# A change to a kernel

A Trainium2 kernel in raw Bass. Each change is traced through the code before it is run; then its result is given, and at the end why.

## The inputs

From the reference program:

~~~python
D_MODEL = 1024
BATCH = 1
SEQ = 512
DEPTH = 2
GRID_W = 64
HEAD_DIM = 64
QBLK = 128
EPS = 1e-6
NEG_INF = -1e30
ROPE_THETA = 10000.0
A_HEADS = 4
A_WIN_R = 8
A_WIN_C = 16
A_COL_BLK = 16
A_KEY_COLS = 32
B_HEADS = 4
B_KV_HEADS = 2
B_WINDOW = 128
T5_BUCKETS = 32
T5_MAX_DIST = 128
C_HEADS = 4
C_KV_HEADS = 2
D_HEADS = 4
D_Q_LORA = 256
D_KV_LORA = 128
D_NOPE = 64
D_ROPE = 32
D_V = 64
N_BRANCH = 4
BRANCH_W = 256
D_FF = ((8 * D_MODEL + 3 * 256 - 1) // (3 * 256)) * 256
A_W = A_HEADS * HEAD_DIM
B_QW = B_HEADS * HEAD_DIM
B_KVW = B_KV_HEADS * HEAD_DIM
C_QW = C_HEADS * HEAD_DIM
C_KVW = C_KV_HEADS * HEAD_DIM
IN_SPLITS = (A_W, A_W, A_W, B_QW, B_KVW, B_KVW, C_QW, C_KVW, C_KVW,
             D_Q_LORA, D_KV_LORA, D_ROPE, N_BRANCH * D_MODEL)
IN_WIDTH = sum(IN_SPLITS)
kernel_name = 'hybrid_gated_encoder_block'
_drawn_inputs = setup_inputs
def setup_inputs(seed: int = 0) -> dict:
    key = jax.random.key(seed)
    ks = jax.random.split(key, 20)
    f32 = jnp.float32
    def nrm(k, shape, scale):
        return jax.random.normal(k, shape, f32) * scale
    def gain(k, shape):
        return 1.0 + 0.05 * jax.random.normal(k, shape, f32)
    return {
        'x': nrm(ks[0], (BATCH, SEQ, D_MODEL), 1.0),
        'w_in': nrm(ks[1], (DEPTH, D_MODEL, IN_WIDTH), D_MODEL ** -0.5),
        'a_rpb': nrm(ks[2], (DEPTH, A_HEADS, 2 * A_WIN_R - 1, 2 * A_WIN_C - 1), 0.5),
        'b_sink': nrm(ks[3], (DEPTH, B_HEADS), 1.0),
        't5_bias': nrm(ks[4], (T5_BUCKETS, B_HEADS), 0.5),
        'c_q_norm': gain(ks[5], (DEPTH, HEAD_DIM)),
        'c_k_norm': gain(ks[6], (DEPTH, HEAD_DIM)),
        'd_q_norm': gain(ks[7], (DEPTH, D_Q_LORA)),
        'd_kv_norm': gain(ks[8], (DEPTH, D_KV_LORA)),
        'd_w_q_up': nrm(ks[9], (DEPTH, D_Q_LORA, D_HEADS * (D_NOPE + D_ROPE)), D_Q_LORA ** -0.5),
        'd_w_kv_up': nrm(ks[10], (DEPTH, D_KV_LORA, D_HEADS * (D_NOPE + D_V)), D_KV_LORA ** -0.5),
        'w_branch': nrm(ks[11], (DEPTH, N_BRANCH, BRANCH_W, D_MODEL), BRANCH_W ** -0.5),
        'w_out': nrm(ks[12], (DEPTH, D_MODEL, D_MODEL), D_MODEL ** -0.5),
        'ln_pre_mix': gain(ks[13], (DEPTH, D_MODEL)),
        'ln_post_mix': gain(ks[14], (DEPTH, D_MODEL)),
        'ln_pre_ffn': gain(ks[15], (DEPTH, D_MODEL)),
        'ln_post_ffn': gain(ks[16], (DEPTH, D_MODEL)),
        'ffn_w_gu': nrm(ks[17], (DEPTH, D_MODEL, 2 * D_FF), D_MODEL ** -0.5),
        'ffn_w_down': nrm(ks[18], (DEPTH, D_FF, D_MODEL), D_FF ** -0.5),
    }
def setup_inputs(seed=0):
    import zlib
    import numpy as np
    out = dict(_drawn_inputs(seed))
    spreads = {}
    factors = {'b_sink': 8.0, 'c_q_norm': 3.47, 'c_k_norm': 3.959, 'd_q_norm': 2.903}
    for name, (base, spread) in spreads.items():
        noise = np.random.default_rng([zlib.crc32(name.encode()), seed]).standard_normal(out[name].shape)
        drawn = base * np.exp(spread * noise) if base else spread * noise
        out[name] = __import__('jax').numpy.asarray(drawn.astype(out[name].dtype))
    for name, factor in factors.items():
        out[name] = (out[name] * factor).astype(out[name].dtype)
    return out
~~~

## The kernel

This version passes the check below. Parts that the changes do not touch are left out, as marked.

~~~python
from contextlib import ExitStack
import numpy as np
import concourse.bass as bass
from concourse import mybir
ALU = mybir.AluOpType
ACT = mybir.ActivationFunctionType
AX = mybir.AxisListType
F32 = mybir.dt.float32
F32R = mybir.dt.float32r
I32 = mybir.dt.int32
P = 128
DM = 1024
KD = DM // P
S = 512
NT = S // P
L = 2
HD = 64
GRID_W, ROWS = 64, 8
# ... lines 19 to 24 left out
BR = "DABC"
W_IN_AT = dict(Aq=0, Ak=256, Av=512, Bq=768, Bkv=1024, Cq=1280, Ckv=1536, Dlat=1792, gates=2208)
N_LAT = W_IN_AT["gates"] - W_IN_AT["Dlat"]
PIECES = []
for _b in BR:
    PIECES += dict(D=[("Dlat0", 4 * N_LAT), ("Dlat1", 4 * N_LAT), ("gateD0", 2048), ("Dup", 1280), ("gateD1", 2048)],
                   A=[("Aq", 2048), ("Ak", 2048), ("Av", 2048)], B=[("Bq", 2048), ("Bkv", 2048), ("Cq", 2048), ("Ckv", 2048)], C=[])[_b]
# ... lines 32 to 46 left out
for _b in BR:
# ... lines 48 to 54 left out
SCORES = {b: [(2 * j + i, t) for j in range(2) for t in range(NT) for i in range(2)] for b in BR}
WORK = []
for _b in BR:
    WORK += dict(D=["Dlat0", "Dlat1", "Dlat2"] + [f"Dq{t}" for t in range(NT)] + [f"Dkv{t}" for t in range(NT)],
                 A=["Aq0", "Aq1", "Ak0", "Ak1", "Av0", "Av1"], B=["Bq0", "Bq1", "Bk", "Bv", "Cq0", "Cq1", "Ckv0", "Ckv1"], C=[])[_b]
# ... lines 60 to 70 stand in the diff
N_TURN = len(TURN)
MIX_DVE, FFN_DVE = 3, 5
N_X = MIX_DVE + KD
LAG = 2
AHEAD = 3
# ... lines 76 to 78 left out
for _b in BR:
    SPLIT += dict(D=[("latent", c) for c in range(3)] + [("V", "D", t) for t in range(NT)]
                  + [(x, h) for h in range(4) for x in ("Dq", "Dk")],
                  A=["Aq0", "Aq1", "Ak0", "Ak1"] + [("V", "A", t) for t in range(NT)],
                  B=["Bq0", "Bq1", "Bk"] + [("V", x, t) for x in "BC" for t in range(NT)],
                  C=[("C", c) for c in range(3)])[_b]
# ... lines 85 to 94 left out
N_COPY = len(COPY)
FEATURE = ["Aq0", "Aq1", "Ak0", "Ak1", "Bq0", "Bq1", "Bk", "Bv"]
STEPS = 3 * KD
BRANCH_STEPS = KD * STEPS
GATE_BEFORE = dict(D=[24, 48, 48, 78, 80, 83, 85, 88, 90, 93, 95, 98], A=[0], B=[0], C=[0])
# ... lines 100 to 109 stand in the diff
    assert points[-1] == end, (b, points[-1], end)
    return [start] + points
GATE_POINTS = {b: gate_points(b) for b in BR}
def gate_point(b, h, n):
# ... lines 114 to 119 stand in the diff
    before, now = GATE_POINTS[b][point:point + 2]
    return [(BR[i // KD], i % KD) for i in range(before // STEPS, now // STEPS)]
def banded(b):
    return b in "AB"
def window(b, t):
    return range(max(0, t - 1), min(NT, t + 2)) if banded(b) else range(NT)
# ... lines 126 to 143 left out
def at(l, per_layer, n):
    return l * per_layer + n
def view(ap, dims):
    return bass.AP(tensor=ap.tensor, offset=ap.offset, ap=[list(ap.ap[0])] + [list(d) for d in dims])
def program(nc, stream, x_in, const_in, params_in, rpb_in, t5_in, hot_in, out):
# ... lines 149 to 153 left out
    def sb(name, shape, dt, offset):
        size = 4 * int(np.prod(shape[1:]))
        assert base + offset + size <= nc.sbuf_usable_end, (name, base + offset + size)
        return nc.alloc_sbuf_tensor_at(name, shape, dt, offset=base + offset)
    K = 1024
    x = sb("x", [P, KD, S], F32, 0)
    h_hi = sb("h_hi", [P, KD, S], F32R, 16 * K)
    h_lo = sb("h_lo", [P, KD, S], F32R, 32 * K)
    raw = sb("raw", [P, 2, 2048], F32, 48 * K)
    w_hi = sb("w_hi", [P, 2, 2048], F32R, 64 * K)
    w_lo = sb("w_lo", [P, 2, 2048], F32R, 80 * K)
    Z = 96 * K
    gates_d = sb("gates_d", [P, KD, S], F32, Z)
    gates = sb("gates", [P, KD, S], F32, Z + 16 * K)
    gates_of, merged = dict(D=gates_d, A=gates, B=gates, C=gates), gates_d
    o_hi = sb("o_hi", [P, 2, S], F32R, Z + 32 * K)
    o_lo = sb("o_lo", [P, 2, S], F32R, Z + 36 * K)
    prob = sb("prob", [P, NT, S], F32, Z + 40 * K)
    pt_hi = sb("pt_hi", [P, 2, S], F32R, Z + 48 * K)
    pt_lo = sb("pt_lo", [P, 2, S], F32R, Z + 52 * K)
    yt = sb("yt", [P, 2, S], F32, Z + 52 * K)
    QT, KT = Z + 56 * K, Z + 72 * K
    qa_hi, qa_lo = (sb(f"qa_{n}", [P, 2, S], F32R, QT + o * K) for n, o in (("hi", 0), ("lo", 4)))
    ka_hi, ka_lo = (sb(f"ka_{n}", [P, 2, S], F32R, KT + o * K) for n, o in (("hi", 4), ("lo", 8)))
    kb_hi, kb_lo = (sb(f"kb_{n}", [P, S], F32R, KT + o * K) for n, o in (("hi", 0), ("lo", 2)))
    qd_hi, qd_lo = (sb(f"qd_{n}", [P, 4, S], F32R, QT + o * K) for n, o in (("hi", 0), ("lo", 8)))
    kd_hi, kd_lo = (sb(f"kd_{n}", [P, 4, S], F32R, KT + o * K) for n, o in (("hi", 0), ("lo", 8)))
# ... lines 181 to 201 left out
    V = Z + 88 * K
# ... lines 203 to 214 left out
        return dict(sq=sb(f"sq_{name}", [P, 2, S], F32, offset), sum=sb(f"sum_{name}", [P, S], F32, offset + 4 * K))
# ... lines 216 to 226 left out
    ident, mean = c("ident"), c("mean")
    negmax, sums, recip, esink, maxima = (tiny[:, 8 * i + 76:8 * i + 84] for i in range(5))
# ... lines 229 to 234 left out
    with ExitStack() as ctx:
        def psum(name):
            return ctx.enter_context(nc.psum_tensor(name, [P, 512], F32))
        def sem(name):
            return ctx.enter_context(nc.semaphore(name))
        main = [psum(f"main{i}") for i in range(2)]
        work = [psum(f"work{i}") for i in range(3)]
        turn = [psum(f"turn{i}") for i in range(2)]
        pv = psum("pv")
# ... lines 244 to 253 left out
        turn_done = sem("turn_done")
        pv_done = sem("pv_done")
        hi_done = sem("hi_done")
        lo_done = sem("lo_done")
# ... lines 258 to 264 stand in the diff
        merged_done = sem("merged_done")
        squared = sem("squared")
        kept_done = sem("kept_done")
        recip_done = sem("recip_done")
# ... lines 269 to 298 left out
        def prob_tile(b, h, t):
            if h % 2 == 0:
                return prob[:, t, :]
            if not banded(b):
                return (odd_d if b == "D" else odd_c)[:, t, :]
            a = (0, 256, 640, 1024)[t]
# ... lines 305 to 310 stand in the diff
        block = ctx.enter_context(nc.Block())
        @block.sync
        def _(sp):
            def load(l, n, slot, size):
# ... lines 315 to 337 left out
        def _(pool):
            pool.sem_inc(piece_split, 2)
            pool.sem_inc(x_pool, X0)
            def split(l, n, slot, size, freed):
# ... lines 342 to 347 left out
                for q in range(QUARTERS + 1):
                    if q < QUARTERS:
                        pool.tensor_scalar(w_hi[:, slot, parts[q]], raw[:, slot, parts[q]], 1.0, 0.0, ALU.mult, ALU.add).then_inc(piece_hi, 1)
# ... lines 351 to 371 left out
            for l in range(0, L):
# ... lines 373 to 375 left out
                for d in range(MIX_DVE, KD):
                    pool.wait_ge(scaled, at(l, 2 * KD, d + 1))
                    pool.tensor_tensor(x[:, d, :], x[:, d, :], kept_m[:, d, :], ALU.add).then_inc(x_pool, 1)
# ... lines 379 to 386 left out
                for i, d in enumerate(range(FFN_DVE, KD)):
                    pool.wait_ge(scaled, at(l, 2 * KD, KD + i + 1))
                    pool.tensor_tensor(x[:, d, :], x[:, d, :], kept_h[:, d, :], ALU.add).then_inc(x_pool, 1)
        @block.tensor
        def _(pe):
# ... lines 392 to 403 left out
            def wait_main(l, m):
# ... lines 405 to 407 left out
                pe.wait_ge(gate_scaled if kind == "gate" else y_used, at(l, 4 * KD, KD * BR.index(b) + j + 1))
            def wait_work(l, w):
# ... lines 410 to 413 left out
                if n[0] == "score":
                    pe.wait_ge(max_done if banded(n[1]) else exp_done, at(l, 64, score_number(*n[1:]) + 1))
                elif n in FEATURE:
                    pe.wait_ge(feature_done, at(l, len(FEATURE), FEATURE.index(n) + 1))
                elif n[:3] == "Ckv":
                    wait_split(l, ("V", "C", 2 * int(n[3]) + 1))
                elif n in COPY:
                    pe.wait_ge(copied, at(l, N_COPY, COPY_AT[n] + 1))
                elif n[:3] == "Dkv":
                    wait_split(l, ("V", "D", int(n[3])))
                elif n[:2] == "Av":
                    wait_split(l, ("V", "A", 2 * int(n[2]) + 1))
                else:
                    wait_split(l, n)
            def wait_turn(l, t):
                p = t - 2
                if p < 0:
                    return
                n = TURN[p]
                if n[0] == "stat":
                    pe.wait_ge(factor_done, at(l, 4, NORMS.index(n[1]) + 1))
                elif n[1] == "pre_ffn":
                    pe.wait_ge(ffn_up, at(l, KF, KF + 2))
                elif n == ("spread", "pre_mix"):
# ... lines 438 to 443 stand in the diff
                    wait_split(l, n)
            def mean_square(l, name):
                sc, t = scratch_of[name], TURN_AT[("stat", name)]
                wait_turn(l, t)
                def tile(sq, first, last):
                    for tt in range(NT):
                        mm = pe.matmul(turn[t % 2][:, tt:tt + 1], sq[:, P * tt:P * tt + P], mean,
                                       start=first and tt == 0, stop=last, skip_group_check=True)
                    return mm
                if name == "pre_mix":
                    pe.wait_ge(summed, at(l, 4 * KD - 2, KD))
                    tile(sc["sum"][:, :], True, True).then_inc(turn_done, 1)
                elif name == "pre_ffn":
                    pe.wait_ge(summed, at(l, 4 * KD - 2, 3 * KD - 1))
                    tile(sc["sum"][:, :], True, True).then_inc(turn_done, 1)
                else:
                    pe.wait_ge(summed, at(l, 4 * KD - 2, 2 * KD - 1 if name == "post_mix" else 4 * KD - 2))
                    tile(sc["sum"][:, :], True, False)
                    pe.wait_ge(squared, at(l, 4 * KD, KD * (NORMS.index(name) + 1)))
                    tile(sc["sq"][:, 1, :], False, True).then_inc(turn_done, 1)
            def spread(l, name):
                t = TURN_AT[("spread", name)]
                wait_turn(l, t)
                pe.wait_ge(factor_done, at(l, 4, NORMS.index(name) + 1))
                for tt in range(NT):
                    mm = pe.matmul(turn[t % 2][:, P * tt:P * tt + P], view(r_out[:, tt:], [[0, P]]), ident, start=True, stop=True)
                mm.then_inc(turn_done, 1)
            def gate_steps(l, b, point):
                for s in range(*GATE_POINTS[b][point:point + 2]):
                    of, j = BR[s // BRANCH_STEPS], s % BRANCH_STEPS // STEPS
                    k, which = s % STEPS // 3, s % 3
                    m = MAIN_AT[("gate", of, j)]
                    if s % STEPS == 0:
                        wait_main(l, m)
                        if j % 2 == 0:
                            wait_piece(l, PIECE[f"gate{of}{j // 2}"])
                    slot = PIECE[f"gate{of}{j // 2}"] % 2
                    col = 256 * k + P * (j % 2)
                    w = (w_lo if which == 2 else w_hi)[:, slot, col:col + P]
                    mm = pe.matmul(main[m % 2][:, :], w, (h_lo if which == 1 else h_hi)[:, k, :],
                                   start=(s % STEPS == 0), stop=(s % STEPS == STEPS - 1))
                    if s % STEPS == STEPS - 1:
                        mm.then_inc(main_done, 1)
            def by_feature(l, name, n, col, width):
                w = WORK_AT[name]
                wait_work(l, w)
                for k in range(KD):
                    a = width * k + col
                    mm = three(work[w % 3][:, :], w_hi[:, n % 2, a:a + P], w_lo[:, n % 2, a:a + P],
                               h_hi[:, k, :], h_lo[:, k, :], k == 0, k == KD - 1)
                mm.then_inc(work_done, 1)
            def by_token(l, name, n, tiles, col, cols, width):
                w = WORK_AT[name]
                wait_work(l, w)
                for i, t in enumerate(tiles):
                    dst = work[w % 3][:, i * cols:(i + 1) * cols]
                    for k in range(KD):
                        a = width * k + col
                        mm = three(dst, h_hi[:, k, P * t:P * t + P], h_lo[:, k, P * t:P * t + P],
                                   w_hi[:, n % 2, a:a + cols], w_lo[:, n % 2, a:a + cols], k == 0, k == KD - 1)
                mm.then_inc(work_done, 1)
            def turn_tiles(l, name, sources, rows=P):
                t = TURN_AT[name]
                wait_turn(l, t)
                for i, src in enumerate(sources):
                    mm = pe.transpose(turn[t % 2][0:rows, P * i:P * i + P], src, ident)
                mm.then_inc(turn_done, 1)
# ... lines 511 to 515 left out
            def keys(b, h):
                if b == "D":
                    return kd_hi[0:DQK, h, :], kd_lo[0:DQK, h, :]
                a = HD * (h % 2)
                if b == "A":
                    return ka_hi[a:a + HD, h // 2, :], ka_lo[a:a + HD, h // 2, :]
                return kb_hi[a:a + HD, :], kb_lo[a:a + HD, :]
            def turn_prob(l, b, h, k):
# ... lines 524 to 533 stand in the diff
                    wait_split(l, ("V", b, NT - 1))
                if h == 2 and k == 0:
                    wait_split(l, ("o", b, 0))
                qs = [q for q in range(NT) if k in window(b, q)]
                a, z = P * qs[0], P * (qs[-1] + 1)
                wait_split(l, ("prob", b, h, k))
                v = slice(HD * (h % 2), HD * (h % 2) + P)
                j = "BC".index(b) if b in "BC" else h // 2
                mm = three(pv[:, a:z], v_hi[:, k, j, v], v_lo[:, k, j, v], pt_hi[:, k % 2, a:z],
                           pt_lo[:, k % 2, a:z], h % 2 == 0 and k == 0, h % 2 == 1 and k == NT - 1, skip_group_check=True)
                if h % 2 == 1 and k == NT - 1:
                    mm.then_inc(pv_done, 1)
            def head_pair(l, b, j):
                even, odd = 2 * j, 2 * j + 1
                (qe_h, qe_l), (ke_h, ke_l) = queries(b, even), keys(b, even)
                (qo_h, qo_l), (ko_h, ko_l) = queries(b, odd), keys(b, odd)
                for t in range(NT):
# ... lines 551 to 567 left out
                    pe.matmul(o, qo_l[:, rows], ko_h[:, cols], start=False, stop=True).then_inc(work_done, 1)
                    gate_steps(l, b, gate_point(b, even, t))
                tiles = [(h, k) for h in (even, odd) for k in range(NT)]
                for i, (h, k) in enumerate(tiles):
                    turn_prob(l, b, h, k)
# ... lines 573 to 580 stand in the diff
                for d in range(KD):
                    m = MAIN_AT[("y", b, d)]
                    wait_main(l, m)
                    for k in range(2):
                        if d == 0:
                            wait_split(l, ("o", b, k))
                        a = DM * k + P * d
                        mm = three(main[m % 2][:, :], w_hi[:, n % 2, a:a + P], w_lo[:, n % 2, a:a + P],
                                   o_hi[:, k, :], o_lo[:, k, :], k == 0, k == 1)
                    mm.then_inc(main_done, 1)
            for l in range(0, L):
                for t in range(3):
                    wait_work(l, WORK_AT[f"Dlat{t}"])
                for k in range(KD):
# ... lines 595 to 598 left out
                    for t in range(NT):
                        mm = three((work[t] if t < 3 else pv)[:, 0:N_LAT],
                                   h_hi[:, k, P * t:P * t + P], h_lo[:, k, P * t:P * t + P],
                                   w_hi[:, slot, a:a + N_LAT], w_lo[:, slot, a:a + N_LAT], k == 0, k == KD - 1)
                        if k == KD - 1:
                            mm.then_inc(work_done if t < 3 else pv_done, 1)
                    if k == 3:
                        mm.then_inc(lat_half, 1)
                pe.wait_ge(loaded, 16)
                mean_square(l, "pre_mix")
                gate_steps(l, "D", 0)
                spread(l, "pre_mix")
                gate_steps(l, "D", 1)
# ... lines 612 to 614 left out
                gate_steps(l, "D", 2)
                n = PIECE["Dup"]
                wait_piece(l, n)
                for t in range(NT):
                    w = WORK_AT[f"Dq{t}"]
                    wait_work(l, w)
                    for j in range(2):
                        if t == 0:
                            wait_split(l, ("latent", j))
                        mm = three(work[w % 3][:, 0:384], lat_hi[:, j, P * t:P * t + P], lat_lo[:, j, P * t:P * t + P],
                                   w_hi[:, n % 2, 384 * j:384 * j + 384], w_lo[:, n % 2, 384 * j:384 * j + 384], j == 0, j == 1)
                    mm.then_inc(work_done, 1)
# ... lines 627 to 632 left out
                gate_steps(l, "D", 3)
# ... lines 634 to 638 left out
                        gate_steps(l, "D", 4 + 2 * h + i)
# ... lines 640 to 660 left out
                pe.wait_ge(feature_done, at(l, len(FEATURE), FEATURE.index("Bv") + 1))
# ... lines 662 to 667 left out
                by_token(l, "Ckv0", PIECE["Ckv"], (0, 1), 0, 256, 256)
                by_token(l, "Ckv1", PIECE["Ckv"], (2, 3), 0, 256, 256)
                wait_split(l, "Bk")
                for j in range(2):
                    head_pair(l, "B", j)
# ... lines 673 to 678 stand in the diff
                    head_pair(l, "C", j)
                branch_out(l, "C")
                for i in range(0, 2):
                    for s in range(2):
                        pe.wait_ge(piece_split, l * NP_ + 2 * i + (OUT0 + s + 3))
                        for j in range(2):
# ... lines 685 to 688 left out
                            for k in range(KD):
# ... lines 690 to 692 left out
                                mm = three(main[m % 2][:, :], w_hi[:, s, a:a + P], w_lo[:, s, a:a + P],
                                           h_hi[:, k, :], h_lo[:, k, :], k == 0, k == KD - 1)
                            mm.then_inc(main_done, 1)
                mean_square(l, "post_mix")
                spread(l, "post_mix")
                def gate_up(i, s, js, ks=range(KD), first=False):
                    for j in js if ks[0] == 0 else ():
                        pe.wait_ge(ffn_up if j else ffn_scaled, l * KF + 2 * i + s + 1)
                    for k in ks:
                        if first:
                            wait_split(l, ("h", "pre_ffn", k))
                        for j in js:
                            a = 256 * k + P * j
                            mm = three(ffn_bank[s][j][:, :], w_hi[:, s, a:a + P], w_lo[:, s, a:a + P],
                                       h_hi[:, k, :], h_lo[:, k, :], k == 0, k == KD - 1)
                            if k == KD - 1:
                                mm.then_inc(main_done, 1)
# ... lines 710 to 723 left out
                for i in range(0, KD // 2):
                    for d in range(2):
                        pe.wait_ge(ffn_up if d else ffn_scaled, at(l, KF, KF + 2))
                        pe.wait_ge(kept_done, l * 2 * KD + 2 * i + KD + d + 1)
                        for s in range(2):
                            pe.wait_ge(piece_split, l * NP_ + 4 * i + (DOWN0 + 2 * d + s + 3))
                            for k in range(KH):
# ... lines 731 to 733 left out
                                mm = three(main[d][:, :], w_hi[:, s, P * k:P * k + P], w_lo[:, s, P * k:P * k + P],
                                           act_hi[:, kk, :], act_lo[:, kk, :], kk == 0, kk == KF - 1)
                            mm.then_inc(main_done if s else down_half, 1)
# ... lines 737 to 739 left out
        def _(act):
            splits = iter(SPLIT[:ACT0] * L)
            def hi(l, name, dst, src, scale=1.0):
                assert next(splits) == name
                act.activation(dst, src, ACT.Copy, scale=scale).then_inc(hi_done, 1)
            def wait_turn_done(l, name):
                act.wait_ge(turn_done, at(l, N_TURN, TURN_AT[name] + 1))
# ... lines 747 to 749 left out
            def copy(l, name, dst, src):
                assert next(copies) == name
                act.activation(dst, src, ACT.Copy).then_inc(copied, 1)
            def keep(l, name):
                i, sc, kept = NORMS.index(name), scratch_of[name], kept_of[name]
                m0 = WOUT0 if name == "post_mix" else DOWNM0
                for d in range(KD):
# ... lines 757 to 760 left out
                    act.activation(kept[:, d, :], main[d % 2][:, :], ACT.Copy, scale=param(name, d)).then_inc(kept_done, 1)
# ... lines 762 to 777 left out
            def gate_tanh(l, b, point):
                for of, j in gate_tiles(b, point):
                    act.wait_ge(gate_scaled, at(l, 4 * KD, KD * BR.index(of) + j + 1))
                    act.activation(gates_of[of][:, j, :], gates_of[of][:, j, :], ACT.Tanh, scale=0.5).then_inc(tanh_done, 1)
            def value_parts(l, b, t, src, scale=1.0):
                hi(l, ("V", b, t), value_place(v_hi, b, t), src, scale)
            def exponent(l, b, h, t):
                n, s = P * len(window(b, t)), stat(b, h, t)
                dst = prob_tile(b, h, t)[:, 0:n]
                src = dst if banded(b) else work[WORK_AT[("score", b, h, t)] % 3][:, 0:n]
                act.wait_ge(max_done, at(l, 64, score_number(b, h, t) + 1))
                e = act.activation(dst, src, ACT.Exp, bias=negmax[:, s:s + 1], accum_out=sums[:, s:s + 1])
                if b == "B":
                    e = act.activation(esink[:, s:s + 1], param("sink", h), ACT.Exp, bias=negmax[:, s:s + 1])
                e.then_inc(exp_done, 1)
            def prob_high(l, b, h, k):
                qs = [q for q in range(NT) if k in window(b, q)]
                a, z = P * qs[0], P * (qs[-1] + 1)
# ... lines 796 to 802 stand in the diff
                hi(l, ("o", b, j), dst, src)
            def head_pair(l, b, j):
                even, odd = 2 * j, 2 * j + 1
                for t in range(NT):
                    exponent(l, b, even, t)
                    exponent(l, b, odd, t)
                    for n in gates_after(b, t):
                        gate_tanh(l, b, gate_point(b, even, n))
# ... lines 811 to 818 stand in the diff
            for d in range(0, KD, 2):
                act.dma_start(x[:, d:d + 2, :], x_in[:, d:d + 2, :]).then_inc(x_loaded[d // 2], 16)
            act.dma_start(const[:, :], const_in).then_inc(loaded, 16)
            act.wait_ge(t5_copied, 1)
            act.dma_start(t5_first, t5_row[:, :]).then_inc(t5_sem, 16)
            for l in range(0, L):
# ... lines 825 to 831 left out
                act.wait_ge(pv_done, at(l, 9, 1))
# ... lines 833 to 838 left out
                for t in range(NT):
                    assert next(copies) == f"Dlat{t}"
                    act.activation(d_tm[:, t, :], banks[t][:, 0:N_LAT], ACT.Copy, scale=r_token[:, t:t + 1]).then_inc(copied, 1)
# ... lines 842 to 889 left out
                for j, (name, dst, scale) in enumerate((("Bq0", qa_hi[:, 0, :], HD ** -0.5), ("Bq1", qa_hi[:, 1, :], HD ** -0.5),
                                                        ("Bk", kb_hi[:, :], 1.0))):
                    act.wait_ge(feature_done, at(l, len(FEATURE), FEATURE.index(name) + 1))
# ... lines 893 to 906 left out
                for j in range(2):
                    copy_tiles(f"Ckv{j}", P, 256)
                    for t in (2 * j, 2 * j + 1):
                        src = work[WORK_AT[f"Ckv{j}"] % 3][:, 256 * (t % 2) + P:256 * (t % 2) + 2 * P]
                        value_parts(l, "C", t, src.rearrange("p (c d) -> p c d", d=HD), r_token[:, t:t + 1])
                for j in range(2):
                    head_pair(l, "B", j)
                for j in range(3):
                    wait_turn_done(l, ("C", j))
# ... lines 916 to 921 stand in the diff
                    head_pair(l, "C", j)
                for d in range(KD):
                    act.wait_ge(merged_done, at(l, 3 * KD, 2 * KD + d + 1))
                    hi(l, ("merged", d), h_hi[:, d, :], merged[:, d, :], 0.5)
                keep(l, "post_mix")
                ffn_input(l)
                for i in range(0, KF // 2):
                    for s in range(2):
# ... lines 930 to 933 left out
                        act.activation(act_hi[:, bass.ds(2 * i + s, 1), :].rearrange("p a s -> p (a s)"), ffn_g[:, s, :],
                                       ACT.Copy).then_inc(hi_done, 1)
                keep(l, "post_ffn")
        @block.vector
        def _(dve):
# ... lines 939 to 944 left out
            def step(l, ins):
                ins.then_inc(chain, 1)
                steps[0] += 1
                dve.wait_ge(chain, at(l, N_CHAIN, steps[0]))
            splits = iter(SPLIT[:ACT0] * L)
            def lo(l, name, dst, src, part, scale=None, after=None):
                assert next(splits) == name
                dve.wait_ge(hi_done, at(l, N_SPLIT, SPLIT_AT[after or name] + 1))
                if scale is None:
                    dve.tensor_tensor(dst, src, part.bitcast(F32), ALU.subtract).then_inc(lo_done, 1)
                else:
                    dve.scalar_tensor_tensor(out=dst, in0=src, scalar=scale, in1=part.bitcast(F32),
                                             op0=ALU.mult, op1=ALU.subtract).then_inc(lo_done, 1)
            def feature_tile(l, name, in_order=False):
                n = FEATURE.index(name)
                dve.wait_ge(work_done, at(l, N_WORK, WORK_AT[name] + 1))
                dst, src, factors = feature[:, n % 4, :], work[WORK_AT[name] % 3][:, :], r_all[:, :]
                if in_order:
                    dst, src, factors = in_sequence(dst), in_blocks(src), in_blocks(factors)
                dve.tensor_tensor(dst, src, factors, ALU.mult).then_inc(feature_done, 1)
            def gate_scale(l, b, point):
                for of, j in gate_tiles(b, point):
                    if j == 0 and of in BR[2:]:
                        dve.wait_ge(y_used, at(l, 4 * KD, KD * BR.index(of)))
                    m = MAIN_AT[("gate", of, j)]
                    dve.wait_ge(main_done, at(l, N_MAIN, m + 2))
                    dve.tensor_tensor(gates_of[of][:, j, :], main[m % 2][:, :], r_all[:, :], ALU.mult).then_inc(gate_scaled, 1)
# ... lines 972 to 1085 left out
            def window_bias(l, h):
                a, blocks = 0, ((1, 2), (0, 3), (0, 2))
                for v, (b0, nb) in enumerate(blocks):
                    src = view(rpb[:, h % 2, 16 * b0:], [[16, nb], [RPB_ROW, ROWS], [1, 16]])
                    mask = view(c("maskA")[:, 48 * v + 16 * b0:], [[16, nb], [0, ROWS], [1, 16]])
                    dst = bias_a[:, h % 2, a:a + nb * P].rearrange("p (b r c) -> p b r c", r=ROWS, c=16)
# ... lines 1092 to 1098 left out
            def maximum(l, b, h, t):
# ... lines 1100 to 1108 left out
                else:
                    bias = bias_b[:, h, (P if t == 0 else 0):(P if t == 0 else 0) + n]
                    least = param("sink", h)
                dve.sem_inc(waited, 1)
                dve.tensor_tensor_reduce(prob_tile(b, h, t)[:, 0:n], scores, bias, 1.0, least, ALU.add, ALU.max,
# ... lines 1114 to 1128 stand in the diff
                lo(l, ("prob", b, h, k), pt_lo[:, k % 2, a:z], turn[TURN_AT[("prob", b, h, k)] % 2][:, a:z], pt_hi[:, k % 2, a:z])
            def output_low(l, b, j):
                dst, src, part = o_lo[:, j, :], pv[:, :], o_hi[:, j, :]
                if b == "B":
                    dst, src, part = in_blocks(dst), in_sequence(src), in_blocks(part)
                lo(l, ("o", b, j), dst, src, part)
            def head_pair(l, b, j):
                even, odd = 2 * j, 2 * j + 1
# ... lines 1137 to 1150 stand in the diff
                        if i == 4:
                            dve.wait_ge(rpb_in_place, 256 * l + 256)
                        window_bias(l, 2 + (i - 4) // 2)
# ... lines 1154 to 1161 stand in the diff
                for d in range(KD):
                    m = MAIN_AT[("y", b, d)]
                    dve.wait_ge(main_done, at(l, N_MAIN, m + 2))
                    dve.wait_ge(tanh_done, at(l, 4 * KD, KD * BR.index(b) + d + 1))
                    dst = merged[:, d, :] if b == BR[0] else yt[:, d % 2, :]
                    if b != BR[0] and d >= 2:
                        dve.wait_ge(merged_done, at(l, 3 * KD, KD * (BR.index(b) - 1) + d - 1))
                    dve.scalar_tensor_tensor(out=dst, in0=gates_of[b][:, d, :], scalar=1.0, in1=main[m % 2][:, :],
                                             op0=ALU.add, op1=ALU.mult).then_inc(y_used, 1)
                    if b != BR[0]:
                        dve.wait_ge(y_used, at(l, 4 * KD, KD * BR.index(b) + d + 1))
                        dve.tensor_tensor(merged[:, d, :], merged[:, d, :], yt[:, d % 2, :], ALU.add).then_inc(merged_done, 1)
# ... lines 1174 to 1177 left out
            for l in range(0, L):
# ... lines 1179 to 1183 left out
                dve.wait_ge(turn_done, at(l, N_TURN, TURN_AT[("spread", "pre_mix")] + 1))
# ... lines 1185 to 1189 left out
                for i, (lo_c, hi_c) in enumerate(((0, QL), (QL, QL + KVL))):
                    dve.tensor_tensor(d_tm[:, :, lo_c:hi_c], d_tm[:, :, lo_c:hi_c],
                                      view(r_out[:, NT * i:], [[1, NT], [0, hi_c - lo_c]]), ALU.mult).then_inc(latents, 1)
# ... lines 1193 to 1207 left out
                dve.tensor_tensor(k_out[:, :, :, 80:96], wide[2], wide[3], ALU.add).then_inc(latents, 1)
                for part in (v_hi, v_lo):
                    dve.memset(part[:, :, :, HD:2 * HD].rearrange("p a b c -> p (a b) c").bitcast(F32), 0.0).then_inc(v_clear, 1)
# ... lines 1211 to 1222 left out
                dve.tensor_tensor(q2, qr[2], qr[3], ALU.add).then_inc(latents, 1)
# ... lines 1224 to 1239 left out
                for t in range(NT):
                    assert next(splits) == ("V", "A", t)
                    dve.wait_ge(hi_done, at(l, N_SPLIT, SPLIT_AT[("V", "A", t | 1)] + 1))
                    for a in range(2):
                        src = work[WORK_AT[f"Av{t // 2}"] % 3][:, 256 * (t % 2) + P * a:256 * (t % 2) + P * a + P]
                        e = dve.scalar_tensor_tensor(out=value_place(v_lo, "A", t)[:, a], in0=src.rearrange("p (c d) -> p c d", d=HD),
                                                     scalar=r_token[:, t:t + 1], in1=value_place(v_hi, "A", t)[:, a].bitcast(F32),
                                                     op0=ALU.mult, op1=ALU.subtract)
# ... lines 1248 to 1257 left out
                for t in range(NT):
                    value_parts(l, "B", t, turn[TURN_AT[f"Bv{t // 2}"] % 2][:, P * (t % 2):P * (t % 2) + P].rearrange("p (c d) -> p c d", d=HD))
                for t in range(NT):
                    src = work[WORK_AT[f"Ckv{t // 2}"] % 3][:, 256 * (t % 2) + P:256 * (t % 2) + 2 * P]
                    value_parts(l, "C", t, src.rearrange("p (c d) -> p c d", d=HD), r_token[:, t:t + 1])
                for j in range(2):
                    head_pair(l, "B", j)
                for j in range(3):
# ... lines 1266 to 1271 stand in the diff
                for j in range(2):
                    head_pair(l, "C", j)
                gate_outputs(l, "C")
                output_factor(l, "post_mix")
# ... lines 1276 to 1285 left out
                for i in range(0, KF // 2):
                    for s in range(2):
# ... lines 1288 to 1291 left out
                        dve.tensor_tensor(ffn_g[:, s, :], gate_bank[:, :], r_ffn[:, :], ALU.mult).then_inc(ffn_scaled, 1)
                        dve.wait_ge(ffn_tanh, n + 1)
                        dve.scalar_tensor_tensor(out=ffn_g[:, s, :], in0=ffn_t[:, s, :], scalar=1.0, in1=ffn_g[:, s, :],
                                                 op0=ALU.add, op1=ALU.mult).then_inc(ffn_gate, 1)
                        dve.wait_ge(ffn_gate, n + 1)
                        dve.wait_ge(main_done, l * N_MAIN + 4 * i + (GUM0 + 2 * s + 3))
                        dve.tensor_tensor(ffn_t[:, s, :], up_bank[:, :], r_ffn[:, :], ALU.mult).then_inc(ffn_up, 1)
                        dve.wait_ge(ffn_up, n + 3)
                        dve.scalar_tensor_tensor(out=ffn_g[:, s, :], in0=ffn_g[:, s, :], scalar=0.5, in1=ffn_t[:, s, :],
                                                 op0=ALU.mult, op1=ALU.mult).then_inc(ffn_full, 1)
# ... lines 1302 to 1417 left out
~~~

## The check

Each version is built for the chip and then run in the instruction-level simulator with its race detector on. The run must end, and the outputs must be finite and agree with the reference within bounds. A version can fail by a data race, a semaphore race, a deadlock, NaN or inf, wrong values, a read of memory that it has not written, or a refusal by the build. The simulator fills memory that was never written with NaN and refuses most reads of bytes that still belong to an earlier tile.

## Change 1, to the kernel above

~~~diff
--- before.py
+++ after.py
@@ -60,11 +60,15 @@
     WORK += [("score", _b, h, t) for h, t in SCORES[_b]]
 WORK_AT = {n: i for i, n in enumerate(WORK)}
 N_WORK = len(WORK)
+SHARE_AFTER = 4
 TURN = [("stat", "pre_mix"), ("spread", "pre_mix")]
 for _b in BR:
     TURN += dict(D=[("latent", c) for c in range(3)] + [(x, h) for h in range(4) for x in ("Dq", "Dk")],
                  B=["Bv0", "Bv1"], C=[("C", c) for c in range(3)]).get(_b, [])
-    TURN += [("prob", _b, h, k) for h in range(4) for k in range(NT)]
+    for _j in range(2):
+        for _i in range(2 * NT):
+            TURN += [("prob", _b, 2 * _j + _i // NT, _i % NT)]
+            TURN += [("share", _b, _j)] if _i == SHARE_AFTER else []
 for _n in ("post_mix", "pre_ffn", "post_ffn"):
     TURN += [("stat", _n), ("spread", _n)]
 TURN_AT = {n: i for i, n in enumerate(TURN)}
@@ -100,10 +104,10 @@
 def gate_points(b):
     start = BR.index(b) * BRANCH_STEPS + EARLY * STEPS * (b == "A")
     end = (BR.index(b) + 1) * BRANCH_STEPS + EARLY * STEPS * (b == "D")
-    spread = dict(D=(6, 6, 6, 18, 5, 5, 3, 2, 3, 2, 3, 2, 10) + (6, 6, 6, 18, 4, 4, 2, 2, 2, 2, 2, 2, 15),
-                  A=(7, 7, 7, 22, 5, 5, 3, 2, 3, 2, 3, 2, 4) + (7, 7, 7, 16, 4, 4, 2, 2, 2, 2, 2, 2, 15),
-                  B=(8, 8, 8, 20, 6, 6, 6, 6, 6, 6, 6, 6, 4) + (8, 8, 8, 20, 6, 6, 6, 6, 6, 6, 6, 6, 4),
-                  C=(9, 9, 9, 28, 6, 6, 4, 4, 4, 4, 4, 4, 5) + (9, 9, 9, 24, 5, 5, 3, 3, 3, 3, 3, 3, 17))[b]
+    spread = dict(D=(7, 7, 7, 12, 4, 4, 3, 3, 3, 3, 3, 3, 10) + (7, 7, 7, 12, 4, 4, 3, 3, 3, 3, 3, 3, 14),
+                  A=(7, 7, 7, 16, 4, 4, 3, 3, 3, 3, 3, 3, 4) + (7, 7, 7, 12, 4, 4, 4, 4, 3, 3, 3, 3, 16),
+                  B=(8, 8, 8, 16, 5, 5, 5, 5, 5, 5, 5, 5, 6) + (8, 8, 8, 16, 6, 6, 6, 6, 6, 6, 6, 6, 18),
+                  C=(10, 10, 10, 20, 5, 5, 5, 5, 5, 5, 5, 5, 6) + (10, 10, 10, 18, 4, 4, 4, 4, 4, 4, 4, 4, 16))[b]
     points = [start + n for n in GATE_BEFORE[b]]
     for n in spread:
         points.append(points[-1] + n)
@@ -114,6 +118,8 @@
     return len(GATE_BEFORE[b]) + 13 * (h // 2) + n
 def score_number(b, h, t):
     return 16 * BR.index(b) + SCORES[b].index((h, t))
+def pair_number(b, j):
+    return 2 * BR.index(b) + j
 def gates_after(b, t):
     return (t,) if banded(b) else {1: (0, 1), 3: (2, 3)}.get(t, ())
 def gate_tiles(b, point):
@@ -258,7 +264,8 @@
         copied = sem("copied")
         max_done = sem("max_done")
         exp_done = sem("exp_done")
-        prob_done = sem("prob_done")
+        share_kept = sem("share_kept")
+        pv_scaled = sem("pv_scaled")
         bias_done = sem("bias_done")
         tanh_done = sem("tanh_done")
         y_used = sem("y_used")
@@ -305,6 +312,8 @@
             return (odd_a if b == "A" else odd_b)[:, a:a + P * len(window(b, t))]
         def stat(b, h, t):
             return 4 * (h % 2) + t
+        def share(j):
+            return o_lo[:, j, :].bitcast(F32)
         def value_place(part, b, t):
             place = part[:, t, :, :].rearrange("p a (c d) -> p a c d", d=HD)[:, :, 0:3:2, :]
             return place if b in "AD" else place[:, "BC".index(b)]
@@ -438,6 +447,8 @@
                     pe.wait_ge(mix_factor, at(l, 1, 1))
                 elif n[0] == "spread":
                     pe.wait_ge(scaled, at(l, 2 * KD, KD))
+                elif n[0] == "share":
+                    pe.wait_ge(share_kept, at(l, 8, pair_number(*n[1:]) + 1))
                 elif n in ("Bv0", "Bv1"):
                     wait_split(l, ("V", "B", 2 * int(n[2]) + 1))
                 else:
@@ -524,10 +535,17 @@
                 t = TURN_AT[("prob", b, h, k)]
                 wait_turn(l, t)
                 qs = [q for q in range(NT) if k in window(b, q)]
-                pe.wait_ge(prob_done, at(l, 64, score_number(b, h, qs[-1]) + 1))
+                pe.wait_ge(exp_done, at(l, 64, score_number(b, h, qs[-1]) + 1))
                 for q in qs:
                     a = P * (k - window(b, q)[0])
                     mm = pe.transpose(turn[t % 2][:, P * q:P * q + P], prob_tile(b, h, q)[:, a:a + P], ident)
+                mm.then_inc(turn_done, 1)
+            def turn_share(l, b, j):
+                t = TURN_AT[("share", b, j)]
+                wait_turn(l, t)
+                pe.wait_ge(recip_done, at(l, 8, pair_number(b, j) + 1))
+                for q in range(NT):
+                    mm = pe.transpose(turn[t % 2][:, P * q:P * q + P], view(recip[:, q:], [[NT, 2], [0, HD]]), ident)
                 mm.then_inc(turn_done, 1)
             def values(l, b, h, k):
                 if h == 0 and k == 0:
@@ -573,8 +591,11 @@
                     gate_steps(l, b, gate_point(b, even, 4 + i))
                     if i:
                         values(l, b, *tiles[i - 1])
+                    if i == SHARE_AFTER:
+                        turn_share(l, b, j)
                 values(l, b, odd, NT - 1)
-                gate_steps(l, b, gate_point(b, even, 12))
+                if (b, j) != ("B", 1):
+                    gate_steps(l, b, gate_point(b, even, 12))
             def branch_out(l, b):
                 n = PIECE[f"branch{b}"]
                 wait_piece(l, n)
@@ -673,6 +694,8 @@
                 for j in range(3):
                     pe.wait_ge(c_ready, at(l, 2, 1 + j // 2))
                     turn_tiles(l, ("C", j), [c_tm[:, t, P * j:P * j + P] for t in range(NT)])
+                    if j == 1:
+                        gate_steps(l, "B", gate_point("B", 2, 12))
                 branch_out(l, "B")
                 wait_split(l, ("C", 2))
                 for j in range(2):
@@ -796,7 +819,7 @@
                 wait_turn_done(l, ("prob", b, h, k))
                 hi(l, ("prob", b, h, k), pt_hi[:, k % 2, a:z], turn[TURN_AT[("prob", b, h, k)] % 2][:, a:z])
             def output_high(l, b, j):
-                act.wait_ge(pv_done, at(l, 9, 1 + 2 * BR.index(b) + j + 1))
+                act.wait_ge(pv_scaled, at(l, 8, pair_number(b, j) + 1))
                 dst, src = o_hi[:, j, :], pv[:, :]
                 if b == "B":
                     dst, src = in_blocks(dst), in_sequence(src)
@@ -811,8 +834,12 @@
                 for i in range(2 * NT):
                     prob_high(l, b, even + i // NT, i % NT)
                     gate_tanh(l, b, gate_point(b, even, 4 + i))
+                    if i == SHARE_AFTER:
+                        wait_turn_done(l, ("share", b, j))
+                        act.activation(share(j), turn[TURN_AT[("share", b, j)] % 2][:, :], ACT.Copy).then_inc(share_kept, 1)
                 output_high(l, b, j)
-                gate_tanh(l, b, gate_point(b, even, 12))
+                if (b, j) != ("B", 1):
+                    gate_tanh(l, b, gate_point(b, even, 12))
             act.sem_inc(kept_done, 2)
             act.dma_start(hot[:, :], hot_in).then_inc(t5_loaded, 16)
             act.dma_start(t5[:, :], t5_in).then_inc(t5_loaded, 16)
@@ -916,6 +943,8 @@
                     src = turn[TURN_AT[("C", j)] % 2][:, :]
                     if j < 2:
                         hi(l, ("C", j), qa_hi[:, j, :], src, HD ** -0.5)
+                        if j == 1:
+                            gate_tanh(l, "B", gate_point("B", 2, 12))
                     else:
                         hi(l, ("C", j), kb_hi[:, :], src)
                 for j in range(2):
@@ -1114,15 +1143,11 @@
                                          maxima[:, s:s + 1]).then_inc(bias_done, 1)
                 dve.wait_ge(bias_done, at(l, 32, score_number(b, h, t) - 16 + 1))
                 dve.tensor_scalar(negmax[:, s:s + 1], maxima[:, s:s + 1], -1.0, None, ALU.mult).then_inc(max_done, 1)
-            def normalise(l, b, h, t):
-                n, s, q = P * len(window(b, t)), stat(b, h, t), score_number(b, h, t)
-                dve.wait_ge(exp_done, at(l, 64, q + 1))
+            def reciprocals(l, b, j):
+                dve.wait_ge(exp_done, at(l, 64, score_number(b, 2 * j + 1, NT - 1) + 1))
                 if b == "B":
-                    step(l, dve.tensor_tensor(sums[:, s:s + 1], sums[:, s:s + 1], esink[:, s:s + 1], ALU.add))
-                dve.reciprocal(recip[:, s:s + 1], sums[:, s:s + 1]).then_inc(recip_done, 1)
-                dve.wait_ge(recip_done, at(l, 64, q + 1))
-                dst = prob_tile(b, h, t)[:, 0:n]
-                dve.tensor_scalar(dst, dst, recip[:, s:s + 1], None, ALU.mult).then_inc(prob_done, 1)
+                    step(l, dve.tensor_tensor(sums, sums, esink, ALU.add))
+                dve.reciprocal(recip, sums).then_inc(recip_done, 1)
             def prob_low(l, b, h, k):
                 qs = [q for q in range(NT) if k in window(b, q)]
                 a, z = P * qs[0], P * (qs[-1] + 1)
@@ -1137,14 +1162,9 @@
                 for t in range(NT):
                     maximum(l, b, even, t)
                     maximum(l, b, odd, t)
-                    if t:
-                        normalise(l, b, even, t - 1)
-                        normalise(l, b, odd, t - 1)
-                    if t == NT - 1:
-                        normalise(l, b, even, t)
-                        normalise(l, b, odd, t)
                     for n in gates_after(b, t):
                         gate_scale(l, b, gate_point(b, even, n))
+                reciprocals(l, b, j)
                 for i in range(2 * NT):
                     prob_low(l, b, even + i // NT, i % NT)
                     if b == "A" and j == 0 and i in (4, 6):
@@ -1154,8 +1174,12 @@
                     if b == "B":
                         c_slice(l, 2 * NT * j + i)
                     gate_scale(l, b, gate_point(b, even, 4 + i))
+                dve.wait_ge(pv_done, at(l, 9, 1 + pair_number(b, j) + 1))
+                dve.wait_ge(share_kept, at(l, 8, pair_number(b, j) + 1))
+                dve.tensor_tensor(pv[:, :], pv[:, :], share(j), ALU.mult).then_inc(pv_scaled, 1)
                 output_low(l, b, j)
-                gate_scale(l, b, gate_point(b, even, 12))
+                if (b, j) != ("B", 1):
+                    gate_scale(l, b, gate_point(b, even, 12))
             def gate_outputs(l, b):
                 def merged_lo(d):
                     lo(l, ("merged", d), h_lo[:, d, :], merged[:, d, :], h_hi[:, d, :], 0.5)
@@ -1266,6 +1290,8 @@
                     src = turn[TURN_AT[("C", j)] % 2][:, :]
                     if j < 2:
                         lo(l, ("C", j), qa_lo[:, j, :], src, qa_hi[:, j, :], HD ** -0.5)
+                        if j == 1:
+                            gate_scale(l, "B", gate_point("B", 2, 12))
                     else:
                         lo(l, ("C", j), kb_lo[:, :], src, kb_hi[:, :])
                 gate_outputs(l, "B")
~~~

### Trace

1. The hunks, in diff order.
- TURN: one ("share", b, j) entry after i == 4 in each pair.
- Gate points: spread tuples changed.
- New `pair_number`.
- Semaphores: `prob_done` out, `share_kept` and `pv_scaled` in.
- `share(j)`: `o_lo[:, j, :]` seen as F32.
- `wait_turn`: branch for share.
- `turn_prob`: waits on `exp_done`.
- `turn_share`: four transposes of `recip` into a turn bank.
- PE `head_pair`: calls it, and defers B's last gate point to after ("C", 1).
- ACT: `output_high` waits on `pv_scaled`; the share copy is added; the gate point is deferred.
- DVE: `normalise` becomes `reciprocals`; `pv` is multiplied in place; the gate point is deferred.

2. Turn order. Is TURN the order in which PE issues? PE at i=4 runs turn_prob(4), gate steps, values(3), turn_share, then turn_prob(5). TURN holds prob 0..4, share, 5..7. They match. With share at T, the bank's previous user is T-2 = prob 3, closed by `wait_split`. T+1 (prob 5) waits on prob 4. T+2 (prob 6) waits `share_kept` at pair_number+1. T+3 (prob 7) waits on prob 5. The next pair's first two entries wait on probs 6 and 7. For B to C, ("C",0) and ("C",1) wait on those same last probs, and ("C",2) on ("C",0).

3. Counts. `share_kept`, `pv_scaled` and `recip_done` each rise once per pair, 8 per layer, and every wait uses `at(l, 8, pair_number + 1)`. D pair 0, layer 0 waits 1; B pair 0 waits 5; C pair 1, layer 1 waits 8+7+1 = 16. `pv_done` is 9 per layer: one for Dlat3, then eight. The new wait `1 + pair_number + 1` equals the old expression.

4. Gate sums. D old: 71+71 = 142; new: 21+12+8+18+10 = 69 and 21+12+8+18+14 = 73, total 142. A: old 72+72; new 67+77 = 144. B: old 96+96; new 86+106 = 192. C: old 96+96; new 96+96 = 192. The endpoint assert still holds.

5. Could the new points deadlock the main banks? Tile m waits for tile m-2 to be scaled, and m-2 finished 24 steps before m starts. The largest new point is 20 steps, so m-2 finished at an earlier point. In D and C, points 0,1 and 2,3 are scaled after t=1 and t=3. C's points 2 and 3 hold 10+20 steps: a tile finished in point 2 releases m only if m starts 24 steps later. At best 20 steps remain after point 2's end, and point 2 starts at step 20 of the pair, so its completions are at 24 (tile 0). Tile 2 starts at step 48, while point 3 ends at 50. Does it need a scale that DVE gives only after t=3? The scale of tile 0 follows maximum(t=3), whose score PE issues before its own point 3. The cycle is absent.

6. Deferred B point. Its 18 steps finish gate B j=7; that tile's first 6 steps lie earlier. PE order is C0, C1, gate, C2, branch_out. ACT does hi C1 then tanh; DVE does lo C1 then scale. `gate_scaled` and `tanh_done` keep their order because no other gate or y lies between, and `("y", "B", 0)` still follows. PE's C2 waits only on the split of ("C",0), which both engines do before the gate.

7. Reciprocals. The wait names (2j+1, NT-1), the last entry of the pair in SCORES. `exponent` has then written all eight columns of `sums`: stat gives 0..3 even, 4..7 odd. For B, `exp_done` follows the `esink` write. The add goes through `step`, so the reciprocal reads finished sums. The next pair's overwrite of `recip` follows DVE's `share_kept` wait, which follows the share's `turn_done` after PE's reads. ACT's overwrite of `sums` is behind the same turn.

8. Share values. `view(recip[:, q:], [[NT, 2], [0, HD]])` gives 64 columns of recip[q] and 64 of recip[4+q]. Transposed, rows 0..63 hold the even head, 64..127 the odd, and column P*q+r is query r of tile q. `pv` uses the same layout through `v = slice(HD * (h % 2), ...)`. B is reordered only later, in `output_high` and `output_low`, so scaling comes in matching order. Scaling after the value product is the same mathematics, and exp minus the row maximum keeps values finite. The operand is a stationary pattern with two free dims; the Trainium skill allows step/count dims after the partition. Whether the transpose helper accepts [P, 2, 64] is not printed.

9. Is `o_lo[:, j]` free at i=4? Its last readers are the previous branch's y matmuls, earlier on PE. MATMULs complete in program order by the Trainium skill's TensorE page, and ACT waits on the share's `turn_done` after them. The earlier DVE write was waited for by PE's `wait_split(("o", b, k))`. DVE reads the share, and `output_low` overwrites it only after `hi_done` of ("o", b, j), itself after `pv_scaled`. Aliases in lines 181 to 201 are not shown.

10. `pv` ordering. The multiply waits `pv_done` and `share_kept`; it has one PSUM input, one SBUF input and a 4-byte output, which the PSUM page of the Trainium skill permits. ACT reads after `pv_scaled`; DVE reads after ACT's increment. PE restarts pv for h=2 behind ("o", b, 0), and for the next branch behind `branch_out`. No two engines meet in the bank.

11. Removed block. `prob_done` guarded the transpose's input; now `exp_done` does, at qs[-1], with ACT in order, and DVE no longer writes the tile after the exp. The next pair's maximum or exp writes it after a score that PE issued behind the old transposes. `pt` slots: values(i-2) precedes turn_prob(i), whose `turn_done` releases prob_high(i).

12. The `step` calls for the `sums` and `esink` add in B fall from 16 per layer to 2, while waits use `at(l, N_CHAIN, steps[0])`. Would layer 1 wait beyond the count? If N_CHAIN were a fixed 14 too large, it would. Its definition and lines 939 to 944 are left out, so this stays an open risk, not a finding.

13. Weighing: printed orders, counts and layouts all hold. The riskiest new access is ACT's early write into `o_lo`, closed by `wait_turn_done(l, ("share", b, j))` behind the previous `branch_out`. The unseen chain constant, which would stall layer 1, is the main residue. The forecast is a pass.

Verdict before the run: it passes the check (chance of passing: 73 in 100).

### Result

The version was refused by the build.

~~~text
AssertionError: matmul: the stationary operand (lhsT) lowers to [[116, 128], [4, 2], [0, 64]], which must be a [K, M] pattern with exactly one free dimension (got 3 dims including the partition dim); slice or rearrange lhsT so its free dims merge (the compiler back end: "RHS AP can only have one free dimension")
  line 399, in program: @block.tensor
  line 663, in _: head_pair(l, "D", j)
  line 595, in head_pair: turn_share(l, b, j)
  line 548, in turn_share: mm = pe.transpose(turn[t % 2][:, P * q:P * q + P], view(recip[:, q:], [[NT, 2], [0, HD]]), ident)
~~~

## Trying a fix

Step 8 of the trace left open whether the helper accepts `[P, 2, 64]`. It does not: the view in `turn_share` lowers to `[[116, 128], [4, 2], [0, 64]]`, two free dims after the partitions, because steps 4 and 0 cannot merge. Each head needs its own one-dim broadcast into its own 64 output rows, as `spread` does for all 128.

~~~diff
--- before.py
+++ after.py
@@ -546,5 +546,7 @@
                 pe.wait_ge(recip_done, at(l, 8, pair_number(b, j) + 1))
                 for q in range(NT):
-                    mm = pe.transpose(turn[t % 2][:, P * q:P * q + P], view(recip[:, q:], [[NT, 2], [0, HD]]), ident)
+                    for i in range(2):
+                        mm = pe.matmul(turn[t % 2][HD * i:HD * i + HD, P * q:P * q + P],
+                                       view(recip[:, NT * i + q:], [[0, HD]]), ident, start=True, stop=True)
                 mm.then_inc(turn_done, 1)
             def values(l, b, h, k):
~~~

Each stationary pattern now has one free dim, `[0, HD]`, and the form is that of `spread`. Rows 0 to 63 receive the even head's reciprocal, rows 64 to 127 the odd head's, in different PSUM quadrants, so neither start flag touches the other half. Eight matmuls still give one `turn_done` increment. An output starting at partition 64 is new in the printed code, and the unseen `N_CHAIN` remains a risk, but both look smaller than the evidence for a pass. Chance of passing: 80 in 100.

The patched version was refused by the build.

~~~text
DOES NOT COMPILE: [INTERNAL_ERROR] [NCC_INLA001] Unhandled exception with message: === BIR verification failed ===
Reason: Instruction output is consumed by FP32r matmult I-3363 but is not rounded to FP32r
Instruction: I-12369
Opcode: Activation
Instruction Source: (Activation: I-12369)Source Kernel "kernel:"File "kernel.py",line 841
Output index: 0
Argument AP:
Access Pattern: [[1024,128],[1,512]]
Offset: 0
Memory Location: {o_lo_58}@SB<0,151680>(128x4096)#Internal DebugInfo: <o_lo_58||[128, 2, 512]>
[cut]
~~~

### A second try, on top of the first

The run shows the first fault gone: the stationary pattern no longer stops the build, and another fault that it hid now shows. The backend names an Activation at line 841, the ACT copy into `share(j)`. Its output `[[1024,128],[1,512]]` at offset 0 of `o_lo_58` is half 0 of `[128, 2, 512]`, so j is 0. `share` returns `o_lo[:, j, :].bitcast(F32)`, so the copy writes unrounded fp32 into a tensor that the FP32r matmuls of `branch_out` read, and the verifier ties the two although `output_low` overwrites the bytes first. Writing F32R would round the factor. The share needs an F32 tensor of its own on the same 4 KiB, as `yt` lies over `pt_lo` in the passing kernel. Both users go through `share`, so one definition mends both halves. The message is cut after the location.

~~~diff
--- before.py
+++ after.py
@@ -175,4 +175,5 @@
     o_hi = sb("o_hi", [P, 2, S], F32R, Z + 32 * K)
     o_lo = sb("o_lo", [P, 2, S], F32R, Z + 36 * K)
+    shares = sb("shares", [P, 2, S], F32, Z + 36 * K)
     prob = sb("prob", [P, NT, S], F32, Z + 40 * K)
     pt_hi = sb("pt_hi", [P, 2, S], F32R, Z + 48 * K)
@@ -314,5 +315,5 @@
             return 4 * (h % 2) + t
         def share(j):
-            return o_lo[:, j, :].bitcast(F32)
+            return shares[:, j, :]
         def value_place(part, b, t):
             place = part[:, t, :, :].rearrange("p a (c d) -> p a c d", d=HD)[:, :, 0:3:2, :]
~~~

The F32 write and the FP32r reads now belong to different tensors, while no bytes move: 36 K to 40 K ends where `prob` begins. The value is read back by DVE as full fp32 and `output_low` writes rounded parts before `branch_out`. The orders of steps 9 and 10 still cover the overlap. Left are the verifier possibly matching by address, against which `yt` speaks, and the unseen chain count. Neither outweighs a likely pass. Chance of passing: 84 in 100.

The patched version passed the check.

The run confirms both repairs together; the patched version was not run on a chip. The first patch cures the stationary operand, with eight matmuls per share in place of four transposes. The second only quiets the verifier: the copy still writes the same unrounded values to the same bytes, and `output_low` still overwrites them before any FP32r matmul reads them. Neither adds a wait, so the change stays whole. "Each head needs its own one-dim broadcast" is too strong: a stationary source holding the 128 columns contiguously also has one free dimension. No other printed place needs mending.

## Why change 1 failed

Two build rules decide the case. By the first message, a stationary operand must have exactly one free dimension after the partitions. The view in `turn_share` cannot be merged: after 64 repeats of one value it jumps four elements. Before the change the printed transposes took plain slices, and `spread` took a broadcast with one dim.

By the second message, an instruction output that the verifier ties to an FP32r matmul must be rounded to FP32r. Before the change the printed writes to `o_lo` were those of `output_low`, into the F32R tensor itself. The early F32 copy broke that, although its bytes are overwritten before `branch_out`. The same bytes under an F32 tensor passed.

On a chip. The build refuses this version, so no program exists and nothing reaches a chip.

The trace in hindsight. Step 8 went wrong. It computed the operand correctly as two free dims, then leaned on "the Trainium skill allows step/count dims after the partition" and left the helper's acceptance as "not printed". The SBUF page of the Trainium skill describes the general operand encoding; the build holds a stationary operand to a narrower rule. The printed kernel gave a contrast: `spread` feeds matmul `view(r_out[:, tt:], [[0, P]])`, and the other printed transposes take plain slices. The only printed stationary view with two unmergeable dims deserved to be weighed as a build risk.

Steps 9 and 13 looked at the share in `o_lo`, but only for its order. Step 1 noted that it is "seen as F32". None asked whether an unrounded write may go into a tensor declared F32R that matmuls read; `yt` over `pt_lo` showed the separate F32 tensor that the kernel uses in such a case.

Step 13 was wrong to say that the printed layouts all hold and to forecast a pass. Step 6 says that PE's C2 "waits only on the split" of ("C",0), but the printed loop also has `pe.wait_ge(c_ready, at(l, 2, 1 + j // 2))`; the slip did not cause the refusal. Step 5 counts only C's first pair and leaves D's points and C's second pair uncounted. Step 12's open risk was not a fault: the patched version makes the same `step` calls and passed.

To carry over. When a change gives a matmul or transpose a hand-built view as its stationary operand, write out the lowered dims and check that the free ones merge into exactly one; a broadcast inside a strided pair does not. When it parks plain fp32 values in the bytes of an F32R tensor that matmuls read, give them an F32 tensor at that address instead of a bitcast.
